# A change to a kernel

A Trainium2 kernel in raw Bass. Each change is traced through the code before it is run; then its result is given, and at the end why.

## The inputs

From the reference program:

~~~python
D_MODEL = 1024
BATCH = 1
SEQ = 256
DEPTH = 1
SC_WIDTH = D_MODEL
CONV_K = 3
GMLP_WIDTH = D_MODEL
GMLP_GROUPS = 8
GMLP_GROUP_DIM = GMLP_WIDTH // GMLP_GROUPS
CHUNK = 128
N_EXPERTS = 32
TOP_K = 4
D_FF = D_MODEL
SWIGLU_LIMIT = 7.0
SWIGLU_ALPHA = 1.702
MOE_BLOCK = 256
NORM_EPS = 1e-6
D_IN = 3 * SC_WIDTH + 2 * GMLP_WIDTH + 2 * D_MODEL
kernel_name = "hybrid_conv_gmlp_moe_adaln_trunk"
_drawn_inputs = setup_inputs
def setup_inputs(seed: int = 0) -> dict:
    key = jax.random.key(seed)
    ks = jax.random.split(key, 19)
    def nrm(k, shape, std):
        return jax.random.normal(k, shape, jnp.float32) * std
    return {
        "x": nrm(ks[0], (BATCH, SEQ, D_MODEL), 1.0),
        "c": nrm(ks[1], (BATCH, D_MODEL), 1.0),
        "w_ada": nrm(ks[2], (DEPTH, D_MODEL, 6 * D_MODEL), 0.5 * D_MODEL ** -0.5),
        "b_ada": nrm(ks[3], (DEPTH, 6 * D_MODEL), 0.1),
        "norm_mix_g": 1.0 + nrm(ks[4], (DEPTH, D_MODEL), 0.05),
        "w_in": nrm(ks[5], (DEPTH, D_MODEL, D_IN), D_MODEL ** -0.5),
        "conv_w": nrm(ks[6], (DEPTH, CONV_K, SC_WIDTH), CONV_K ** -0.5),
        "w_spatial": nrm(ks[7], (DEPTH, GMLP_GROUPS, CHUNK, CHUNK), CHUNK ** -0.5),
        "b_spatial": 1.0 + nrm(ks[8], (DEPTH, GMLP_GROUPS, CHUNK), 0.1),
        "ln_v_g": 1.0 + nrm(ks[9], (DEPTH, GMLP_WIDTH), 0.05),
        "w_out": nrm(ks[10], (DEPTH, D_MODEL, D_MODEL), D_MODEL ** -0.5),
        "norm_ffn_g": 1.0 + nrm(ks[11], (DEPTH, D_MODEL), 0.05),
        "router_w": nrm(ks[12], (DEPTH, D_MODEL, N_EXPERTS), D_MODEL ** -0.5),
        "router_b": nrm(ks[13], (DEPTH, N_EXPERTS), 0.01),
        "w_gate_up": nrm(ks[14], (DEPTH, N_EXPERTS, D_MODEL, 2 * D_FF), D_MODEL ** -0.5),
        "b_gate_up": nrm(ks[15], (DEPTH, N_EXPERTS, 2 * D_FF), 0.02),
        "w_down": nrm(ks[16], (DEPTH, N_EXPERTS, D_FF, D_MODEL), D_FF ** -0.5),
        "b_down": nrm(ks[17], (DEPTH, N_EXPERTS, D_MODEL), 0.02),
        "final_norm_g": 1.0 + nrm(ks[18], (D_MODEL,), 0.05),
    }
def setup_inputs(seed=0):
    import zlib
    import numpy as np
    out = dict(_drawn_inputs(seed))
    spreads = {}
    factors = {'b_spatial': 3.601, 'ln_v_g': 6.097, 'router_b': 11.754, 'b_gate_up': 8.0, 'b_down': 8.0}
    for name, (base, spread) in spreads.items():
        noise = np.random.default_rng([zlib.crc32(name.encode()), seed]).standard_normal(out[name].shape)
        drawn = base * np.exp(spread * noise) if base else spread * noise
        out[name] = __import__('jax').numpy.asarray(drawn.astype(out[name].dtype))
    for name, factor in factors.items():
        out[name] = (out[name] * factor).astype(out[name].dtype)
    return out
~~~

## The kernel

This version passes the check below. Parts that the changes do not touch are left out, as marked.

~~~python
import concourse.bass as bass
from concourse import mybir
from contextlib import ExitStack
def hybrid_trunk(nc, x_in, c_in, w_ada, b_ada, norm_mix_g, w_in, conv_w, w_spatial, b_spatial, ln_v_g,
                 w_out, norm_ffn_g, router_w, router_b, w_gate_up, b_gate_up, w_down, b_down,
                 final_norm_g, out):
    f32r = mybir.dt.float32r
    f32, i32, u32, bf16 = mybir.dt.float32, mybir.dt.int32, mybir.dt.uint32, mybir.dt.bfloat16
    ALU, ACT, AX = mybir.AluOpType, mybir.ActivationFunctionType, mybir.AxisListType
    ds = bass.ds
    P = 128
    DEPTH, D, D_IN = w_in.shape
    T = x_in.shape[1]
    E = router_w.shape[2]
    FF = w_down.shape[2]
    NG = w_spatial.shape[1]
    TOP_K = 4
    LIMIT, ALPHA, EPS = 7.0, 1.702, 1e-6
    TA = T // P
    KT = D // P
    HALF = 512
    NH = D // HALF
    CAP = 32
    MAXR = T // CAP
    NQ = P // CAP
    QC = D // NQ
    KQ = QC // P
    ALL_ROUNDS = T * TOP_K // CAP + E
    PARTS = 3
    QW = HALF // P
    assert DEPTH == 1 and T == 2 * P and D == 2 * HALF and FF == D and NG == KT and E == 32
    SC_X, SC_B, SC_C, U_, V_, GATE_A, GATE_B = range(7)
    SECTIONS = [SC_C, SC_X, SC_B, GATE_A, U_, GATE_B]
    NS = len(SECTIONS)
    UW = KT * HALF
    RING = 3
    SLOTS = 10
    SPLITS = 2
# ... lines 39 to 48 left out
    NU = len(units)
    ctx = ExitStack()
    with ctx:
        def sb(name, shape, dt=f32):
            return ctx.enter_context(nc.sbuf_tensor(name, shape, dt))
        def sem(name):
            return ctx.enter_context(nc.semaphore(name))
        with ExitStack() as early:
            def sb1(name, shape, dt=f32):
                return early.enter_context(nc.sbuf_tensor(name, shape, dt))
# ... lines 59 to 68 left out
        W = sb("W", [P, SLOTS * UW])
        hT = sb("hT", [P, KT, T])
        mT = sb("mT", [P, KT, T])
        x_sb = sb("x_sb", [P, TA, D])
        HV = sb("HV", [P, TA, D])
        mod = sb("mod", [P, 3, HALF])
        EW = sb("EW", [P, 3 * HALF])
# ... lines 76 to 81 left out
        stat = sb("stat", [P, 64])
        rounds = sb("rounds", [1, E], i32)
        def slot(n, k=1):
            return W[:, n * UW:(n + k) * UW]
# ... lines 86 to 110 left out
        b_dn = EW[:, 0:2 * HALF]
        part = EW[:, 2 * HALF:2 * HALF + T]
        wT = EW[:, 2 * HALF + T:2 * HALF + 2 * T]
# ... lines 114 to 125 left out
        def w_half(n, rows_):
            return slot(n, 2).rearrange("p (k n) -> p k n", k=KT)[:, rows_, :]
        PAIRS = SLOTS // 2
        GATE, UP, DOWN = range(3)
        TURN = PAIRS
        TURNS = (E - 2) // TURN
        assert TURNS * TURN + 2 == E
        def block_slot(b):
            return 2 * (0, 4, 1, 2, 3)[b % PAIRS]
        def block_uses(b):
            return b // PAIRS + 1
        work = mT[:, :, :].rearrange("p k t -> p (k t)")
        S = work[:, 0:256].rearrange("p (a s) -> p a s", a=TA)
# ... lines 139 to 143 left out
        wts4 = work[:, 1280:1280 + TA * P].rearrange("p (a n) -> p a n", a=TA)
        sel = work[:, 1536:1536 + P].rearrange("p (j s) -> p j s", j=4)
        work2 = hT[:, :, :].rearrange("p k t -> p (k t)")
        yw = work2[:, 0:QC]
        yr = work2[:, QC:2 * QC]
        yp = work2[:, 2 * QC:2 * QC + PARTS * QC // 2].bitcast(bf16).rearrange("p (m n) -> p m n", m=PARTS)
        ST = work2[:, 4 * QC:4 * QC + T // 2].bitcast(bf16)
        gs, sg, ua = EW[:, 0:QC], EW[:, HALF:HALF + QC], EW[:, 2 * HALF:2 * HALF + QC]
        gfin = slot(block_slot(3 * (E - 2) + UP))[:, 0:D]
        B = [ctx.enter_context(nc.psum_tensor(f"B{n}", [P, HALF], f32)) for n in range(8)]
        Yb = B[0:NQ]
        G, Ub, Db, Xb = B[4], B[5], B[6], B[7]
        ranks = B[4][:, 0:3 * E]
        s_x = sem("s_x"); s_rows = sem("s_rows"); s_bada = sem("s_bada"); s_bada_rest = sem("s_bada_rest"); s_first = sem("s_first"); s_gffn = sem("s_gffn")
# ... lines 158 to 164 left out
        act_step = sem("act_step")
# ... lines 166 to 168 left out
        mod_ready = sem("mod_ready"); modT_done = sem("modT_done")
# ... lines 170 to 180 left out
        fs_row = sem("fs_row"); fs_done = sem("fs_done"); fh_done = sem("fh_done")
        fhT_done = sem("fhT_done"); fhT_ready = sem("fhT_ready"); shl_done = sem("shl_done"); shl_ready = sem("shl_ready"); h2_ready = sem("h2_ready"); h2T_done = sem("h2T_done"); h2T_act = sem("h2T_act"); h2T_dve = sem("h2T_dve")
        part_done = sem("part_done"); part_ready = sem("part_ready"); lg_done = sem("lg_done")
        top_ready = sem("top_ready"); exp_done = sem("exp_done"); mask_ready = sem("mask_ready")
        wts_ready = sem("wts_ready"); rank_done = sem("rank_done"); wT_done = sem("wT_done")
        wT_ready = sem("wT_ready"); table_ready = sem("table_ready"); y_zero = sem("y_zero"); pos_moved = sem("pos_moved"); over_ready = sem("over_ready")
        y_open = sem("y_open"); dn_zero = sem("dn_zero"); yw_ready = sem("yw_ready"); st_ready = sem("st_ready"); y_cut = sem("y_cut"); y_rest = sem("y_rest")
        s_block = [[sem(f"s_block{r}{q}") for q in range(4)] for r in range(PAIRS)]
        s_ready = sem("s_ready"); sw_ready = sem("sw_ready"); sel_ready = sem("sel_ready")
        gathered = sem("gathered"); hg_ready = sem("hg_ready"); hTg_done = sem("hTg_done")
        hTg_ready = sem("hTg_ready"); gate_done = sem("gate_done"); gmin_ready = sem("gmin_ready")
        sig_ready = sem("sig_ready"); gs_ready = sem("gs_ready"); swT_done = sem("swT_done")
        swT_ready = sem("swT_ready"); up_done = sem("up_done"); clip_done = sem("clip_done")
        act_ready = sem("act_ready"); actT_done = sem("actT_done"); actT_ready = sem("actT_ready")
        down_done = sem("down_done"); y_ready = sem("y_ready"); released = sem("released")
        y_all = sem("y_all"); gf_done = sem("gf_done"); gf_sb = sem("gf_sb"); x3_ready = sem("x3_ready")
        x3_sq = sem("x3_sq"); x3_var = sem("x3_var"); x3_std = sem("x3_std"); o_ready = sem("o_ready")
        ba = b_ada[0].rearrange("(i j n) -> j i n", i=3, j=4)
        ada_v = w_ada[0].rearrange("(q k p) n -> q p k n", k=2, p=P)
        in_v = w_in[0].rearrange("(k p) n -> p k n", p=P)
# ... lines 201 to 203 left out
        SS, VAR, STD, RST = 0, 4, 6, 8
        VS, NMU, VSS, VVAR, VSTD, VRST = 10, 14, 16, 18, 20, 22
        SS2, VAR2, STD2, RST2 = 24, 30, 32, 34
        SS3, VAR3, STD3, RST3 = 36, 42, 44, 46
        WARM = 49
        WSL = 48
        dve_order = [(h, s, b) for h in range(NH) for s in SECTIONS if s not in (SC_C, U_) for b in range(2)]
        def dve_bank(h, s, b):
            return dve_order.index((h, s, b)) + 1
        act_order = [(h, s, b) for h in range(NH) for s in SECTIONS if s in (SC_C, GATE_A, U_, GATE_B) for b in range(2)]
        def act_bank(h, s, b):
            return act_order.index((h, s, b)) + 1
        def raw_slot(n):
            return raw[:, (n % RING) * UW:(n % RING + 1) * UW]
        def product_done(eng, j):
            if j < NH:
                eng.wait_ge(v_done, TA * (j + 1))
            elif j < NH + NH * NS:
                eng.wait_ge(sec_done, 2 * (j - NH) + 2)
            else:
                eng.wait_ge(mix_done, TA * (j - NH - NH * NS + 1))
        def part_of(t, c):
            k = KT // SPLITS
            return t[:, c * k:(c + 1) * k, :]
        block = ctx.enter_context(nc.Block())
        @block.sync
        def _(sp):
# ... lines 231 to 270 left out
            def load(b, e, qs=range(4)):
                src = (gu_v[e, :, :, :, 0:FF], gu_v[e, :, :, :, FF:2 * FF], dn_v[e, :, :, :, :])[b % 3]
                for q in qs:
                    sp.dma_start(w_half(block_slot(b), slice(2 * q, 2 * q + 2)), src[q]).then_inc(s_block[b % PAIRS][q], 16)
# ... lines 275 to 293 left out
            with sp.Fori(0, TURNS) as i:
                for b in range(PAIRS, PAIRS + 3 * TURN):
                    sp.wait_ge(released, 3 * TURN * i + b - PAIRS + 1)
                    load(b, TURN * i + b // 3)
            b = 3 * E - 1
            sp.wait_ge(released, b - PAIRS + 1)
            load(b, E - 1)
            sp.wait_ge(released, 3 * (E - 2) + UP + 1)
            sp.dma_start(gfin, final_norm_g[:].partition_broadcast(P)).then_inc(s_gfin, 16)
            for a in range(TA):
                sp.wait_ge(o_ready, NH * (a + 1))
                sp.dma_start(out[0, a * P:(a + 1) * P, :], x_sb[:, a, :]).then_inc(s_out, 16)
            sp.wait_ge(s_out, 16 * TA)
        @block.gpsimd
        def _(pool):
            done = [0]
            def one(ins, signal):
                ins.then_inc(pool_step, 1)
                done[0] += 1
                pool.wait_ge(pool_step, done[0])
                if signal is not None:
                    pool.nop().then_inc(signal, 1)
            G_ = nc.gpsimd
            one(G_.memset(ident[:, :], 0.0), None)
            one(G_.affine_select(out=ident[:, :], in_=ident[:, :], compare_op=ALU.not_equal, fill=1.0,
                                 base=0, pattern=[[-1, P]], channel_multiplier=1), c_ident)
            one(G_.iota(iota[:, :], pattern=[[1, CAP]], base=0, channel_multiplier=0,
                        allow_small_or_imprecise_dtypes=True), c_iota)
            pool.wait_ge(s_ws, 16)
            one(G_.affine_select(out=ws_nat, in_=ws_nat, compare_op=ALU.is_ge, fill=0.0,
                                 base=0, pattern=[[0, NG], [-1, P]], channel_multiplier=1), ws_masked)
            pool.wait_ge(cols_ready, 1)
            one(G_.memset(b_dn[E:2 * E, :], 0.0), None)
            one(G_.memset(b_dn[2 * E:4 * E, :], 0.0), dn_zero)
            one(G_.memset(below, 1.0), None)
            one(G_.affine_select(out=below, in_=below, compare_op=ALU.is_gt, fill=0.0,
                                 base=0, pattern=[[1, P]], channel_multiplier=-1), None)
            one(G_.memset(ones, 1.0), None)
            one(G_.memset(stack, 0.0), None)
            for j in range(4):
                v = stack[32 * j:32 * j + 32, :]
                one(G_.affine_select(out=v, in_=v, compare_op=ALU.not_equal, fill=1.0,
                                     base=0, pattern=[[-1, E]], channel_multiplier=1), c_late if j == 3 else None)
            pool.wait_ge(lg_done, 1)
            one(G_.memset(yp, 0.0), y_zero)
            one(G_.memset(ST, 0.0), y_zero)
            pool.nop().then_inc(yw_ready, 1)
            pool.nop().then_inc(y_ready, 1)
            pool.nop().then_inc(swT_ready, 1)
            pool.nop().then_inc(st_ready, 1)
        @block.scalar
        def _(act):
            A = nc.scalar.activation
# ... lines 347 to 349 left out
            for a in range(TA):
                A(junk[a], x_sb[:, a, :], ACT.Square, accum_out=stat[:, SS + a:SS + a + 1]).then_inc(x_sq, 1)
            act.wait_ge(x_var, 1)
            A(stat[:, STD:STD + TA], stat[:, VAR:VAR + TA], ACT.Sqrt).then_inc(x_std, 1)
            act.wait_ge(cols_ready, 1)
            A(cT, cols[:, 4 * KT:5 * KT], ACT.Silu).then_inc(silu_done, 1)
            def split_high(j, cs=range(SPLITS)):
                n = split_units[j]
                src = raw_slot(n).rearrange("p (k n) -> p k n", k=KT)
                for c in cs:
                    if j == 0 and c == 0:
                        act.wait_ge(s_first, 16)
                    else:
                        act.wait_ge(s_slot[n % RING], 16 * (n // RING + 1))
                    if j >= 2 and c == 0:
                        product_done(act, j - 2)
                    A(part_of(wh[j % 2], c), part_of(src, c), ACT.Copy).then_inc(split_h, 1)
# ... lines 367 to 390 left out
            def m_high(h, b):
                act.wait_ge(m_sum, 2 * h + b + 1)
                A(mh[:, 4 * h + 2 * b:4 * h + 2 * b + 2, :], accB[:, 2 * b:2 * b + 2, :], ACT.Copy).then_inc(mh_ready, 1)
# ... lines 394 to 455 left out
            def one_round(last=False):
                n = act.snap(rnd, min_val=0, max_val=ALL_ROUNDS)
                act.wait_ge(gmin_ready, n + 1)
                A(sg, gs, ACT.Sigmoid, scale=ALPHA).then_inc(sig_ready, 1)
                if not last:
                    act.wait_ge(gathered, n + 2)
                    A(hg, Db[:, 0:QC], ACT.Copy).then_inc(hg_ready, 1)
                act.wait_ge(actT_done, n + 1)
                A(actT, Xb[:, 0:QC].rearrange("p (q s) -> p q s", q=KQ), ACT.Copy).then_inc(actT_ready, 1)
                act.wait_ge(swT_done, n + 1)
                A(SwT, Ub[:, 0:T], ACT.Copy, accum_out=stat[:, WSL:WSL + 1]).then_inc(swT_ready, 1)
                act.wait_ge(down_done, n + 1)
                act.wait_ge(swT_ready, n + 2)
                A(yw, Db[:, 0:QC], ACT.Copy, scale=stat[:, WSL:WSL + 1]).then_inc(yw_ready, 1)
                act.reg_add(rnd, rnd, 1)
            def expert(e, last=False):
                more = act.value_load(rounds[0:1, ds(e, 1)], min_val=0, max_val=MAXR - 1)
                with act.If(more > 0):
                    with act.Fori(0, more):
                        one_round()
                one_round(last)
# ... lines 477 to 479 left out
                    expert(TURN * i + r)
            expert(E - 2)
            expert(E - 1, last=True)
            for h in range(NH):
                act.wait_ge(gf_done, h + 1)
                A(HV[:, 0, h * HALF:(h + 1) * HALF], B[4 + h][:, :], ACT.Copy).then_inc(gf_sb, 1)
            for n in range(TA * NH):
                act.wait_ge(x3_ready, n + 1)
                a, h = n // NH, n % NH
                A(EW[:, HALF * (n % 2):HALF * (n % 2) + HALF], x_sb[:, a, h * HALF:(h + 1) * HALF], ACT.Square,
                  accum_out=stat[:, SS3 + 2 * a + h:SS3 + 2 * a + h + 1]).then_inc(x3_sq, 1)
                act.wait_ge(x3_sq, n + 1)
                if n % NH == NH - 1:
                    act.wait_ge(x3_var, a + 1)
                    A(stat[:, STD3 + a:STD3 + a + 1], stat[:, VAR3 + a:VAR3 + a + 1], ACT.Sqrt).then_inc(x3_std, 1)
        @block.vector
        def _(dve):
            V = nc.vector
            steps = [0]
            def step(ins):
                steps[0] += 1
                ins.then_inc(dve_step, 1)
                dve.wait_ge(dve_step, steps[0])
            dve.wait_ge(x_sq, TA)
            V.tensor_scalar(stat[:, VAR:VAR + TA], stat[:, SS:SS + TA], 1.0 / D, EPS, ALU.mult, ALU.add).then_inc(x_var, 1)
            dve.wait_ge(x_std, 1)
            step(V.reciprocal(stat[:, RST:RST + TA], stat[:, STD:STD + TA]))
# ... lines 507 to 512 left out
            def add_bias(i):
                if i == 0:
                    dve.wait_ge(s_bada, 64)
                if i == 1:
                    dve.wait_ge(s_bada_rest, 64)
                dve.wait_ge(ada_used, 4 * (i + 1))
                V.tensor_tensor(mod[:, i, :], B[7][:, :], mod[:, i, :], ALU.add).then_inc(mod_ready, 1)
# ... lines 520 to 531 left out
            def split_low(j, cs=range(SPLITS)):
                src = raw_slot(split_units[j]).rearrange("p (k n) -> p k n", k=KT)
                for c in cs:
                    dve.wait_ge(split_h, SPLITS * j + c + 1)
                    V.tensor_tensor(part_of(wl[j % 2], c), part_of(src, c), part_of(wh[j % 2], c).bitcast(f32), ALU.subtract).then_inc(split_l, 1)
# ... lines 537 to 558 left out
            def tiles(bank):
                return bank[:, :].rearrange("p (t n) -> p t n", n=T)
            def m_low(h, b):
                dve.wait_ge(mh_ready, 2 * h + b + 1)
                t2 = slice(4 * h + 2 * b, 4 * h + 2 * b + 2)
                V.tensor_tensor(ml[:, t2, :], accB[:, 2 * b:2 * b + 2, :], mh[:, t2, :].bitcast(f32), ALU.subtract).then_inc(m_ready, 1)
            dve.wait_ge(s_bs, 16)
            for h in range(NH):
                for n, s in enumerate(SECTIONS):
                    for b in range(2):
# ... lines 569 to 604 left out
                        elif s == GATE_B:
                            dve.wait_ge(sec_act, act_bank(h, s, b))
                            V.tensor_tensor(accC[:, two, :], accC[:, two, :], tiles(sig), ALU.mult).then_inc(sec_dve, 1)
                            dve.wait_ge(sec_dve, dve_bank(h, s, b))
                            V.tensor_tensor(accB[:, two, :], accB[:, two, :], accC[:, two, :], ALU.add).then_inc(m_sum, 1)
                    if s == U_:
                        add_bias(1 + h)
# ... lines 612 to 615 left out
            V.tensor_copy(shm.rearrange("p (j q) -> p j q", j=NH), st_[:, 2:4, :, 0]).then_inc(fhT_ready, 1)
            dve.wait_ge(s_gffn, 16 * NH)
            dve.wait_ge(mod_ready, 3)
            V.scalar_tensor_tensor(mod[0:64, 2, :], mod[0:64, 2, :], 1.0, gffn, ALU.add, ALU.mult).then_inc(fs_row, 1)
            dve.wait_ge(fs_row, 1)
            for n in range(TA * NH):
                a, h = n % TA, n // TA
                cs = slice(h * HALF, (h + 1) * HALF)
                dve.wait_ge(mix_done, n + 1)
                dve.wait_ge(gm_sb, h + 1)
                step(V.tensor_tensor(HV[:, a, cs], B[n][:, :], gate[h], ALU.mult))
                V.tensor_tensor(x_sb[:, a, cs], x_sb[:, a, cs], HV[:, a, cs], ALU.add).then_inc(x2_ready, 1)
                dve.wait_ge(x2_ready, n + 1)
                dve.wait_ge(fs_done, h + 1)
                V.tensor_tensor(HV[:, a, cs], x_sb[:, a, cs], B[6 + h][:, :], ALU.mult).then_inc(xs_ready, 1)
                if n == TA - 1:
                    dve.wait_ge(shl_done, 1)
# ... lines 633 to 640 left out
            def h_norm(h, a):
                cs = slice(h * HALF, (h + 1) * HALF)
                dve.wait_ge(fh_done, h + 1)
                V.scalar_tensor_tensor(HV[:, a, cs], HV[:, a, cs], stat[:, RST2 + a:RST2 + a + 1], B[4 + h][:, :], ALU.mult, ALU.add).then_inc(h2_ready, 1)
# ... lines 645 to 674 left out
            def select(e):
                for a in range(TA):
                    V.tensor_scalar(S[:, a, :].rearrange("p (g s) -> p g s", g=NQ), iota[:, :].unsqueeze(1).broadcast_to([P, NQ, CAP]),
                                    pos[:, a, ds(e, 1)], None, ALU.is_equal).then_inc(s_ready, 1)
            def select_weighted(e):
                for a in range(TA):
                    V.tensor_scalar(Sw[:, a, :].rearrange("p (g s) -> p g s", g=NQ), iota[:, :].unsqueeze(1).broadcast_to([P, NQ, CAP]),
                                    pos[:, a, ds(e, 1)], wts[:, a, ds(e, 1)], ALU.is_equal, ALU.mult).then_inc(sw_ready, 1)
            def select_bias(e):
                V.tensor_copy(sel, ident[:, ds(4 * e, 4)].unsqueeze(2).broadcast_to([P, 4, CAP])).then_inc(sel_ready, 1)
# ... lines 685 to 702 left out
            def one_round(e, follower, last=False):
                n = dve.snap(rnd, min_val=0, max_val=ALL_ROUNDS)
                if not last:
                    dve.wait_ge(sw_ready, TA * n + TA)
                    V.tensor_scalar(pos[:, :, ds(e, 1)], pos[:, :, ds(e, 1)], -float(CAP), None, ALU.add).then_inc(pos_moved, 1)
                    dve.wait_ge(gathered, n + 1)
                    dve.wait_ge(pos_moved, n + 1)
                    select(follower)
                dve.wait_ge(gate_done, n + 1)
                V.tensor_scalar(gs, G[:, 0:QC], LIMIT, None, ALU.min).then_inc(gmin_ready, 1)
                dve.wait_ge(sig_ready, n + 1)
                V.tensor_tensor(gs, gs, sg, ALU.mult).then_inc(gs_ready, 1)
                dve.wait_ge(up_done, n + 1)
                V.tensor_scalar(ua, Ub[:, 0:QC], LIMIT, -LIMIT, ALU.min, ALU.max).then_inc(clip_done, 1)
                dve.wait_ge(gs_ready, n + 1)
                dve.wait_ge(clip_done, n + 1)
                V.scalar_tensor_tensor(ua, ua, 1.0, gs, ALU.add, ALU.mult).then_inc(act_ready, 1)
                if not last:
                    dve.wait_ge(hTg_done, n + 2)
                    V.tensor_copy(hTg, G[:, 0:QC].rearrange("p (q s) -> p q s", q=KQ)).then_inc(hTg_ready, 1)
                    dve.wait_ge(swT_done, n + 1)
                    select_weighted(follower)
                    if follower is not e:
                        select_bias(follower)
                dve.wait_ge(swT_ready, n + 2)
                V.tensor_scalar(ST, SwT, 0.0, None, ALU.not_equal).then_inc(st_ready, 1)
                dve.wait_ge(yw_ready, n + 2)
                V.tensor_copy(yp[:, 0, :], yw).then_inc(y_cut, 1)
                dve.wait_ge(y_cut, 2 * n + 1)
                V.tensor_tensor(yr, yw, yp[:, 0, :], ALU.subtract).then_inc(y_rest, 1)
                dve.wait_ge(y_rest, n + 1)
                V.tensor_copy(yp[:, 1, :], yr).then_inc(y_cut, 1)
                dve.wait_ge(y_cut, 2 * n + 2)
                V.tensor_tensor(yp[:, 2, :], yr, yp[:, 1, :], ALU.subtract).then_inc(y_ready, 1)
                dve.reg_add(rnd, rnd, 1)
            def expert(e, last=False):
                more = dve.value_load(rounds[0:1, ds(e, 1)], min_val=0, max_val=MAXR - 1)
                with dve.If(more > 0):
                    with dve.Fori(0, more):
                        one_round(e, e)
                one_round(e, e + 1, last)
            with dve.Fori(0, TURNS) as i:
                for r in range(TURN):
                    expert(TURN * i + r)
            expert(E - 2)
            expert(E - 1, last=True)
            dve.wait_ge(y_all, 1)
            for a in range(TA):
                for g in range(NQ):
                    cs = slice(g * QC, (g + 1) * QC)
                    dve.wait_ge(gf_sb, NH if a else g * QC // HALF + 1)
                    step(V.tensor_tensor(HV[:, 1, cs], Yb[g][:, a * QC:(a + 1) * QC], HV[:, 0, cs], ALU.mult))
                    ins = V.tensor_tensor(x_sb[:, a, cs], x_sb[:, a, cs], HV[:, 1, cs], ALU.add)
                    if g % 2:
                        ins.then_inc(x3_ready, 1)
                        dve.wait_ge(x3_ready, NH * a + g // 2 + 1)
                    else:
                        step(ins)
            for a in range(TA):
                v, s_ = stat[:, VAR3 + a:VAR3 + a + 1], SS3 + 2 * a
                dve.wait_ge(x3_sq, NH * (a + 1))
                step(V.tensor_tensor(v, stat[:, s_:s_ + 1], stat[:, s_ + 1:s_ + 2], ALU.add))
                V.tensor_scalar(v, v, 1.0 / D, EPS, ALU.mult, ALU.add).then_inc(x3_var, 1)
                dve.wait_ge(x3_std, a + 1)
                step(V.reciprocal(stat[:, RST3 + a:RST3 + a + 1], stat[:, STD3 + a:STD3 + a + 1]))
                dve.wait_ge(s_gfin, 16)
                for h in range(NH):
                    cs = slice(h * HALF, (h + 1) * HALF)
                    V.scalar_tensor_tensor(x_sb[:, a, cs], x_sb[:, a, cs], stat[:, RST3 + a:RST3 + a + 1],
                                           gfin[:, cs], ALU.mult, ALU.mult).then_inc(o_ready, 1)
        @block.tensor
        def _(pe):
            M = nc.tensor.matmul
            TR = nc.tensor.transpose
            def arrived(n):
                pe.wait_ge(s_slot[n % RING], 16 * (n // RING + 1))
            def split_ready(j, k):
                if k % (KT // SPLITS) == 0:
                    pe.wait_ge(split_l, SPLITS * j + k // (KT // SPLITS) + 1)
            def product(o, k, left, right):
                for n, (i, j) in enumerate(((0, 0), (0, 1), (1, 0))):
                    t = M(o, left[i], right[j], start=(k == 0 and n == 0), stop=(k == KT - 1 and n == 2))
                return t
# ... lines 786 to 832 left out
            def spatial(c):
                if c == 0:
                    pe.wait_ge(v_ready, TA)
                    pe.wait_ge(v_gelu, TA * NH)
                else:
                    pe.wait_ge(sp_used, c)
                for g in (2 * c, 2 * c + 1):
                    for a in range(TA):
                        o = T * (g % 2) + P * a
                        t = M(B[6][:, o:o + P], HV[:, a, g * P:(g + 1) * P], wsT[:, g, :], start=True, stop=True)
                t.then_inc(sp_done, 1)
# ... lines 844 to 872 left out
            def spread(dst, i, j, signal):
                M(dst[:, :], ident[:, 32 * j:32 * j + 1].broadcast_to([P, P]), mod[:, i, :], start=True, stop=True).then_inc(signal, 1)
            def turn_x(h, a):
                for q in range(QW):
                    k = QW * h + q
                    t = TR(B[TA * h + a][:, P * q:P * q + P], HV[:, a, k * P:(k + 1) * P], ident[:, :])
                t.then_inc(h2T_done, 1)
            def route(ks):
                for k in ks:
                    j = k % 4
                    t = M(B[6][32 * j:32 * j + 32, 0:T], rw[:, k, :], hT[:, k, :], start=(k < 4), stop=(k >= 4))
                return t
# ... lines 885 to 887 left out
            for h in range(NH):
                j = NH + NS * NH + h
                for ks in (range(0, KT - 2), range(KT - 2, KT)):
# ... lines 891 to 904 left out
                        for q in range(QW):
                            t = TR(B[6][:, P * q:P * q + P], mod[:, 1, P * q:P * q + P], ident[:, :])
                        t.then_inc(fhT_done, 1)
                    if h == NH - 1 and ks[0] == 0:
                        pe.wait_ge(xs_ready, TA)
                        for a in range(TA):
                            turn_x(0, a)
# ... lines 912 to 916 left out
                if h == 0:
                    pe.wait_ge(fs_row, 1)
                    pe.wait_ge(fhT_ready, 1)
                    for i in range(NH):
                        spread(B[6 + i], 2, i, fs_done)
                    pe.wait_ge(gm_sb, NH)
                    for i in range(NH):
# ... lines 924 to 942 left out
            M(ranks[:, 2 * E:3 * E], ones, mask[:, 0, :], start=True, stop=False)
            M(ranks[:, 2 * E:3 * E], ones, mask[:, 1, :], start=False, stop=True).then_inc(rank_done, 1)
            def gather():
                for a in range(TA):
                    for g in range(NQ):
                        t = M(Db[CAP * g:CAP * g + CAP, 0:QC], S[:, a, CAP * g:CAP * g + CAP], HV[:, a, g * QC:(g + 1) * QC],
                              start=(a == 0), stop=(a == TA - 1))
                t.then_inc(gathered, 1)
            def turn(dst, src, signal):
                for q in range(KQ):
                    t = TR(dst[:, P * q:P * q + P], src[:, P * q:P * q + P], ident[:, :])
                t.then_inc(signal, 1)
            def open_sum(g):
                for a in range(TA):
                    M(Yb[g][:, a * QC:(a + 1) * QC], wT[:, a * P:(a + 1) * P], b_dn[:, g * QC:(g + 1) * QC],
                      start=(a == 0), stop=True, skip_group_check=True)
            pe.wait_ge(s_ready, TA)
            pe.wait_ge(h2_ready, TA * NH)
            gather()
# ... lines 962 to 966 left out
            pe.wait_ge(table_ready, 1)
            turn(G, hg, hTg_done)
            pe.wait_ge(wT_ready, 1)
            pe.wait_ge(s_bdn, 16)
            pe.wait_ge(dn_zero, 1)
            for g in range(NQ):
                open_sum(g)
            pe.wait_ge(y_zero, 2)
            pe.wait_ge(s_bgu, 16)
            rnd = pe.alloc_register("pe_round")
            pe.reg_mov(rnd, 0)
            def stream(dst, src, b, uses, first):
                for k in range(KT):
                    if k % 2 == 0:
                        pe.wait_ge(s_block[b % PAIRS][k // 2], 16 * uses)
                    for g in range(NQ):
                        t = M(dst[CAP * g:CAP * g + CAP, 0:QC], src[:, k % KQ, CAP * (k // KQ):CAP * (k // KQ) + CAP],
                              w_half(block_slot(b), k)[:, g * QC:(g + 1) * QC], start=(first and k == 0), stop=(k == KT - 1))
                return t
            def bias(dst, j0):
                ts = [M(dst[CAP * g:CAP * g + CAP, 0:QC], sel[:, j0 + g // 2, :], b_gu[:, QC * (g % 2):QC * (g % 2) + QC],
                        start=True, stop=False) for g in range(NQ)]
                return ts[0]
            def scatter():
                for a in range(TA):
                    for m in range(PARTS):
                        for g in range(NQ):
                            rows_ = slice(CAP * g, CAP * g + CAP)
                            t = M(Yb[g][:, a * QC:(a + 1) * QC], ST[rows_, a * P:(a + 1) * P], yp[rows_, m, :],
                                  start=False, stop=True, skip_group_check=True)
                return t
            def one_round(e, b, turns, done, last=False):
                n = pe.snap(rnd, min_val=0, max_val=ALL_ROUNDS)
                uses = [3 * turns + block_uses(b + i) for i in range(3)]
                pe.wait_ge(sel_ready, e + 1)
                pe.wait_ge(hTg_ready, n + 1)
                bias(G, 0)
                stream(G, hTg, b + GATE, uses[GATE], False).then_inc(gate_done, 1)
                pe.wait_ge(swT_ready, n + 1)
                t = bias(Ub, 2)
                if done:
                    t.then_inc(released, 1)
                stream(Ub, hTg, b + UP, uses[UP], False).then_inc(up_done, 1)
                if not last:
                    pe.wait_ge(yw_ready, n + 1)
                    pe.wait_ge(s_ready, TA * n + 2 * TA)
                    gather()
                pe.wait_ge(y_ready, n + 1)
                pe.wait_ge(st_ready, n + 1)
                t = scatter()
                if done:
                    t.then_inc(released, 1)
                pe.wait_ge(act_ready, n + 1)
                turn(Xb, ua, actT_done)
                if not last:
                    pe.wait_ge(hg_ready, n + 2)
                    turn(G, hg, hTg_done)
                pe.wait_ge(sw_ready, TA * n + TA)
                for a in range(TA):
                    t = TR(Ub[:, a * P:(a + 1) * P], Sw[:, a, :], ident[:, :])
                t.then_inc(swT_done, 1)
                pe.wait_ge(actT_ready, n + 1)
                stream(Db, actT, b + DOWN, uses[DOWN], True).then_inc(down_done, 1)
                if done:
                    pe.wait_ge(down_done, n + 1)
                    pe.nop().then_inc(released, 1)
                pe.reg_add(rnd, rnd, 1)
            def expert(e, b, turns, last=False):
                more = pe.value_load(rounds[0:1, ds(e, 1)], min_val=0, max_val=MAXR - 1)
                with pe.If(more > 0):
                    with pe.Fori(0, more):
                        one_round(e, b, turns, False)
                one_round(e, b, turns, True, last)
# ... lines 1040 to 1042 left out
            expert(E - 2, 0, TURNS)
            expert(E - 1, 3, TURNS, last=True)
            n = pe.snap(rnd, min_val=0, max_val=ALL_ROUNDS)
            pe.wait_ge(swT_ready, n + 1)
            for j in range(NH):
                spread(B[4 + j], 2, 2 + j, gf_done)
            pe.wait_ge(y_ready, n + 1)
            pe.wait_ge(st_ready, n + 1)
            scatter().then_inc(y_all, 1)
_INS = ["x", "c", "w_ada", "b_ada", "norm_mix_g", "w_in", "conv_w", "w_spatial", "b_spatial", "ln_v_g",
        "w_out", "norm_ffn_g", "router_w", "router_b", "w_gate_up", "b_gate_up", "w_down", "b_down",
        "final_norm_g"]
def kernel(**inputs):
# ... lines 1056 to 1061 left out
    for name in _INS:
        a = _np.ascontiguousarray(inputs[name])
        arrays[f"in_{name}_dram"] = a
        args.append(nc.dram_tensor(f"in_{name}_dram", a.shape, _mybir.dt.from_np(a.dtype), kind="ExternalInput").ap())
    shape = tuple(inputs["x"].shape)
    args.append(nc.dram_tensor("out_0_dram", shape, _mybir.dt.float32, kind="ExternalOutput").ap())
# ... lines 1068 to 1071 left out
~~~

## The check

Each version is built for the chip and then run in the instruction-level simulator with its race detector on. The run must end, and the outputs must be finite and agree with the reference within bounds. A version can fail by a data race, a semaphore race, a deadlock, NaN or inf, wrong values, a read of memory that it has not written, or a refusal by the build. The simulator fills memory that was never written with NaN and refuses most reads of bytes that still belong to an earlier tile. The race detector takes semaphore waits and drains, with what follows from them, as order. Queue order serves between TensorE's matmuls and transposes, except in the row-tile case below; on another engine it does not order a compute instruction's write after an earlier compute instruction's read, whatever the distance. It also counts as data races, when nothing orders them, two engines on one PSUM bank and 32-partition quadrant, reads included; two matmuls from different row tiles of one tiling mode into one bank and quadrant; and two Pool instructions in which different Q7 cores both read or both write the same 16 partitions, the cores being counted from each operand's start partition. A wait on an engine's compute instruction covers its earlier compute instructions. Most reads of SBUF or PSUM bytes last written under another tensor's name are refused, padding included.

## Change 1, to the kernel above

~~~diff
--- before.py
+++ after.py
@@ -144,14 +144,16 @@
         wts4 = work[:, 1280:1280 + TA * P].rearrange("p (a n) -> p a n", a=TA)
         sel = work[:, 1536:1536 + P].rearrange("p (j s) -> p j s", j=4)
         work2 = hT[:, :, :].rearrange("p k t -> p (k t)")
+        gfq = work[:, 1664:1664 + QC]
         yw = work2[:, 0:QC]
         yr = work2[:, QC:2 * QC]
-        yp = work2[:, 2 * QC:2 * QC + PARTS * QC // 2].bitcast(bf16).rearrange("p (m n) -> p m n", m=PARTS)
+        yp = work2[:, 2 * QC:3 * QC].bitcast(bf16).rearrange("p (m n) -> p m n", m=2)
         ST = work2[:, 4 * QC:4 * QC + T // 2].bitcast(bf16)
+        ys = work2[0:PARTS * CAP, 5 * QC:7 * QC].bitcast(bf16)
         gs, sg, ua = EW[:, 0:QC], EW[:, HALF:HALF + QC], EW[:, 2 * HALF:2 * HALF + QC]
         gfin = slot(block_slot(3 * (E - 2) + UP))[:, 0:D]
         B = [ctx.enter_context(nc.psum_tensor(f"B{n}", [P, HALF], f32)) for n in range(8)]
-        Yb = B[0:NQ]
+        Yb = [B[0:NH], B[NH:2 * NH]]
         G, Ub, Db, Xb = B[4], B[5], B[6], B[7]
         ranks = B[4][:, 0:3 * E]
         s_x = sem("s_x"); s_rows = sem("s_rows"); s_bada = sem("s_bada"); s_bada_rest = sem("s_bada_rest"); s_first = sem("s_first"); s_gffn = sem("s_gffn")
@@ -184,7 +186,7 @@
         top_ready = sem("top_ready"); exp_done = sem("exp_done"); mask_ready = sem("mask_ready")
         wts_ready = sem("wts_ready"); rank_done = sem("rank_done"); wT_done = sem("wT_done")
         wT_ready = sem("wT_ready"); table_ready = sem("table_ready"); y_zero = sem("y_zero"); pos_moved = sem("pos_moved"); over_ready = sem("over_ready")
-        y_open = sem("y_open"); dn_zero = sem("dn_zero"); yw_ready = sem("yw_ready"); st_ready = sem("st_ready"); y_cut = sem("y_cut"); y_rest = sem("y_rest")
+        dn_zero = sem("dn_zero"); yw_ready = sem("yw_ready"); st_ready = sem("st_ready"); y_cut = sem("y_cut"); y_rest = sem("y_rest"); y_moved = sem("y_moved"); y_low = sem("y_low"); gf_used = sem("gf_used")
         s_block = [[sem(f"s_block{r}{q}") for q in range(4)] for r in range(PAIRS)]
         s_ready = sem("s_ready"); sw_ready = sem("sw_ready"); sel_ready = sem("sel_ready")
         gathered = sem("gathered"); hg_ready = sem("hg_ready"); hTg_done = sem("hTg_done")
@@ -192,9 +194,9 @@
         sig_ready = sem("sig_ready"); gs_ready = sem("gs_ready"); swT_done = sem("swT_done")
         swT_ready = sem("swT_ready"); up_done = sem("up_done"); clip_done = sem("clip_done")
         act_ready = sem("act_ready"); actT_done = sem("actT_done"); actT_ready = sem("actT_ready")
-        down_done = sem("down_done"); y_ready = sem("y_ready"); released = sem("released")
-        y_all = sem("y_all"); gf_done = sem("gf_done"); gf_sb = sem("gf_sb"); x3_ready = sem("x3_ready")
-        x3_sq = sem("x3_sq"); x3_var = sem("x3_var"); x3_std = sem("x3_std"); o_ready = sem("o_ready")
+        down_done = sem("down_done"); released = sem("released")
+        y_all = sem("y_all"); gf_done = sem("gf_done"); x3_ready = sem("x3_ready")
+        x3_sq = sem("x3_sq"); x3_var = sem("x3_var"); x3_std = sem("x3_std"); o_ready = sem("o_ready"); xg_ready = sem("xg_ready"); oa_ready = sem("oa_ready"); rst_ready = sem("rst_ready")
         ba = b_ada[0].rearrange("(i j n) -> j i n", i=3, j=4)
         ada_v = w_ada[0].rearrange("(q k p) n -> q p k n", k=2, p=P)
         in_v = w_in[0].rearrange("(k p) n -> p k n", p=P)
@@ -301,8 +303,8 @@
             sp.wait_ge(released, 3 * (E - 2) + UP + 1)
             sp.dma_start(gfin, final_norm_g[:].partition_broadcast(P)).then_inc(s_gfin, 16)
             for a in range(TA):
-                sp.wait_ge(o_ready, NH * (a + 1))
-                sp.dma_start(out[0, a * P:(a + 1) * P, :], x_sb[:, a, :]).then_inc(s_out, 16)
+                sp.wait_ge((oa_ready, o_ready)[a], NH)
+                sp.dma_start(out[0, a * P:(a + 1) * P, :], HV[:, a, :]).then_inc(s_out, 16)
             sp.wait_ge(s_out, 16 * TA)
         @block.gpsimd
         def _(pool):
@@ -335,10 +337,11 @@
                 one(G_.affine_select(out=v, in_=v, compare_op=ALU.not_equal, fill=1.0,
                                      base=0, pattern=[[-1, E]], channel_multiplier=1), c_late if j == 3 else None)
             pool.wait_ge(lg_done, 1)
-            one(G_.memset(yp, 0.0), y_zero)
+            one(G_.memset(ys, 0.0), y_zero)
             one(G_.memset(ST, 0.0), y_zero)
             pool.nop().then_inc(yw_ready, 1)
-            pool.nop().then_inc(y_ready, 1)
+            pool.nop().then_inc(y_moved, 2 * NQ)
+            pool.nop().then_inc(y_low, NQ)
             pool.nop().then_inc(swT_ready, 1)
             pool.nop().then_inc(st_ready, 1)
         @block.scalar
@@ -464,9 +467,10 @@
                 A(actT, Xb[:, 0:QC].rearrange("p (q s) -> p q s", q=KQ), ACT.Copy).then_inc(actT_ready, 1)
                 act.wait_ge(swT_done, n + 1)
                 A(SwT, Ub[:, 0:T], ACT.Copy, accum_out=stat[:, WSL:WSL + 1]).then_inc(swT_ready, 1)
-                act.wait_ge(down_done, n + 1)
-                act.wait_ge(swT_ready, n + 2)
-                A(yw, Db[:, 0:QC], ACT.Copy, scale=stat[:, WSL:WSL + 1]).then_inc(yw_ready, 1)
+                for m in range(2):
+                    act.wait_ge(y_cut, 2 * n + m + 1)
+                    for g in range(NQ):
+                        A(ys[CAP * m:CAP * m + CAP, g * QC:(g + 1) * QC], yp[CAP * g:CAP * g + CAP, m, :], ACT.Copy).then_inc(y_moved, 1)
                 act.reg_add(rnd, rnd, 1)
             def expert(e, last=False):
                 more = act.value_load(rounds[0:1, ds(e, 1)], min_val=0, max_val=MAXR - 1)
@@ -480,18 +484,20 @@
                     expert(TURN * i + r)
             expert(E - 2)
             expert(E - 1, last=True)
-            for h in range(NH):
-                act.wait_ge(gf_done, h + 1)
-                A(HV[:, 0, h * HALF:(h + 1) * HALF], B[4 + h][:, :], ACT.Copy).then_inc(gf_sb, 1)
+            A(stat[:, WARM:WARM + 1], stat[:, VVAR:VVAR + 1], ACT.Sqrt).then_inc(act_step, 1)
             for n in range(TA * NH):
                 act.wait_ge(x3_ready, n + 1)
                 a, h = n // NH, n % NH
                 A(EW[:, HALF * (n % 2):HALF * (n % 2) + HALF], x_sb[:, a, h * HALF:(h + 1) * HALF], ACT.Square,
                   accum_out=stat[:, SS3 + 2 * a + h:SS3 + 2 * a + h + 1]).then_inc(x3_sq, 1)
                 act.wait_ge(x3_sq, n + 1)
-                if n % NH == NH - 1:
-                    act.wait_ge(x3_var, a + 1)
-                    A(stat[:, STD3 + a:STD3 + a + 1], stat[:, VAR3 + a:VAR3 + a + 1], ACT.Sqrt).then_inc(x3_std, 1)
+            act.wait_ge(x3_var, 1)
+            A(stat[:, STD3:STD3 + TA], stat[:, VAR3:VAR3 + TA], ACT.Sqrt).then_inc(x3_std, 1)
+            act.wait_ge(rst_ready, 1)
+            for h in range(NH):
+                cs = slice(h * HALF, (h + 1) * HALF)
+                act.wait_ge(xg_ready, h + 1)
+                A(HV[:, 0, cs], HV[:, 0, cs], ACT.Copy, scale=stat[:, RST3:RST3 + 1]).then_inc(oa_ready, 1)
         @block.vector
         def _(dve):
             V = nc.vector
@@ -618,6 +624,12 @@
             dve.wait_ge(mod_ready, 3)
             V.scalar_tensor_tensor(mod[0:64, 2, :], mod[0:64, 2, :], 1.0, gffn, ALU.add, ALU.mult).then_inc(fs_row, 1)
             dve.wait_ge(fs_row, 1)
+            dve.wait_ge(s_bdn, 16)
+            for h in range(NH):
+                dve.wait_ge(gf_done, h + 1)
+                step(V.tensor_tensor(b_dn[0:E, h * HALF:(h + 1) * HALF], b_dn[0:E, h * HALF:(h + 1) * HALF], B[7 - h][0:E, :], ALU.mult))
+                for g in (2 * h, 2 * h + 1):
+                    V.tensor_copy(gfq[CAP * g:CAP * g + CAP, :], B[7 - h][CAP * g:CAP * g + CAP, (g % 2) * QC:(g % 2) * QC + QC]).then_inc(gf_used, 1)
             for n in range(TA * NH):
                 a, h = n % TA, n // TA
                 cs = slice(h * HALF, (h + 1) * HALF)
@@ -726,6 +738,8 @@
                         select_bias(follower)
                 dve.wait_ge(swT_ready, n + 2)
                 V.tensor_scalar(ST, SwT, 0.0, None, ALU.not_equal).then_inc(st_ready, 1)
+                dve.wait_ge(down_done, n + 1)
+                V.scalar_tensor_tensor(yw, Db[:, 0:QC], stat[:, WSL:WSL + 1], gfq, ALU.mult, ALU.mult).then_inc(yw_ready, 1)
                 dve.wait_ge(yw_ready, n + 2)
                 V.tensor_copy(yp[:, 0, :], yw).then_inc(y_cut, 1)
                 dve.wait_ge(y_cut, 2 * n + 1)
@@ -733,7 +747,9 @@
                 dve.wait_ge(y_rest, n + 1)
                 V.tensor_copy(yp[:, 1, :], yr).then_inc(y_cut, 1)
                 dve.wait_ge(y_cut, 2 * n + 2)
-                V.tensor_tensor(yp[:, 2, :], yr, yp[:, 1, :], ALU.subtract).then_inc(y_ready, 1)
+                for g in range(NQ):
+                    rows_ = slice(CAP * g, CAP * g + CAP)
+                    V.tensor_tensor(ys[2 * CAP:3 * CAP, g * QC:(g + 1) * QC], yr[rows_, :], yp[rows_, 1, :], ALU.subtract).then_inc(y_low, 1)
                 dve.reg_add(rnd, rnd, 1)
             def expert(e, last=False):
                 more = dve.value_load(rounds[0:1, ds(e, 1)], min_val=0, max_val=MAXR - 1)
@@ -746,30 +762,24 @@
                     expert(TURN * i + r)
             expert(E - 2)
             expert(E - 1, last=True)
-            dve.wait_ge(y_all, 1)
-            for a in range(TA):
-                for g in range(NQ):
-                    cs = slice(g * QC, (g + 1) * QC)
-                    dve.wait_ge(gf_sb, NH if a else g * QC // HALF + 1)
-                    step(V.tensor_tensor(HV[:, 1, cs], Yb[g][:, a * QC:(a + 1) * QC], HV[:, 0, cs], ALU.mult))
-                    ins = V.tensor_tensor(x_sb[:, a, cs], x_sb[:, a, cs], HV[:, 1, cs], ALU.add)
-                    if g % 2:
-                        ins.then_inc(x3_ready, 1)
-                        dve.wait_ge(x3_ready, NH * a + g // 2 + 1)
-                    else:
-                        step(ins)
-            for a in range(TA):
-                v, s_ = stat[:, VAR3 + a:VAR3 + a + 1], SS3 + 2 * a
-                dve.wait_ge(x3_sq, NH * (a + 1))
-                step(V.tensor_tensor(v, stat[:, s_:s_ + 1], stat[:, s_ + 1:s_ + 2], ALU.add))
-                V.tensor_scalar(v, v, 1.0 / D, EPS, ALU.mult, ALU.add).then_inc(x3_var, 1)
-                dve.wait_ge(x3_std, a + 1)
-                step(V.reciprocal(stat[:, RST3 + a:RST3 + a + 1], stat[:, STD3 + a:STD3 + a + 1]))
-                dve.wait_ge(s_gfin, 16)
+            for a in range(TA):
+                dve.wait_ge(y_all, a + 1)
                 for h in range(NH):
                     cs = slice(h * HALF, (h + 1) * HALF)
-                    V.scalar_tensor_tensor(x_sb[:, a, cs], x_sb[:, a, cs], stat[:, RST3 + a:RST3 + a + 1],
-                                           gfin[:, cs], ALU.mult, ALU.mult).then_inc(o_ready, 1)
+                    V.tensor_tensor(x_sb[:, a, cs], x_sb[:, a, cs], Yb[a][h][:, :], ALU.add).then_inc(x3_ready, 1)
+            dve.wait_ge(s_gfin, 16)
+            dve.wait_ge(x3_ready, TA * NH)
+            V.tensor_tensor(HV[:, 0, 0:HALF], x_sb[:, 0, 0:HALF], gfin[:, 0:HALF], ALU.mult).then_inc(xg_ready, 1)
+            dve.wait_ge(x3_sq, TA * NH)
+            step(V.tensor_tensor(stat[:, VAR3:VAR3 + TA], stat[:, SS3:SS3 + 4:2], stat[:, SS3 + 1:SS3 + 4:2], ALU.add))
+            V.tensor_scalar(stat[:, VAR3:VAR3 + TA], stat[:, VAR3:VAR3 + TA], 1.0 / D, EPS, ALU.mult, ALU.add).then_inc(x3_var, 1)
+            V.tensor_tensor(HV[:, 0, HALF:D], x_sb[:, 0, HALF:D], gfin[:, HALF:D], ALU.mult).then_inc(xg_ready, 1)
+            dve.wait_ge(x3_std, 1)
+            V.reciprocal(stat[:, RST3:RST3 + TA], stat[:, STD3:STD3 + TA]).then_inc(rst_ready, 1)
+            dve.wait_ge(rst_ready, 1)
+            for h in range(NH):
+                cs = slice(h * HALF, (h + 1) * HALF)
+                V.scalar_tensor_tensor(HV[:, 1, cs], x_sb[:, 1, cs], stat[:, RST3 + 1:RST3 + 2], gfin[:, cs], ALU.mult, ALU.mult).then_inc(o_ready, 1)
         @block.tensor
         def _(pe):
             M = nc.tensor.matmul
@@ -905,6 +915,7 @@
                         for q in range(QW):
                             t = TR(B[6][:, P * q:P * q + P], mod[:, 1, P * q:P * q + P], ident[:, :])
                         t.then_inc(fhT_done, 1)
+                        spread(B[7], 2, 2, gf_done)
                     if h == NH - 1 and ks[0] == 0:
                         pe.wait_ge(xs_ready, TA)
                         for a in range(TA):
@@ -917,6 +928,8 @@
                 if h == 0:
                     pe.wait_ge(fs_row, 1)
                     pe.wait_ge(fhT_ready, 1)
+                    spread(B[6], 2, 3, gf_done)
+                    pe.wait_ge(gf_used, NQ)
                     for i in range(NH):
                         spread(B[6 + i], 2, i, fs_done)
                     pe.wait_ge(gm_sb, NH)
@@ -952,10 +965,9 @@
                 for q in range(KQ):
                     t = TR(dst[:, P * q:P * q + P], src[:, P * q:P * q + P], ident[:, :])
                 t.then_inc(signal, 1)
-            def open_sum(g):
-                for a in range(TA):
-                    M(Yb[g][:, a * QC:(a + 1) * QC], wT[:, a * P:(a + 1) * P], b_dn[:, g * QC:(g + 1) * QC],
-                      start=(a == 0), stop=True, skip_group_check=True)
+            def open_sum(a, h):
+                M(Yb[a][h][:, :], wT[:, a * P:(a + 1) * P], b_dn[:, h * HALF:(h + 1) * HALF],
+                  start=True, stop=True, skip_group_check=True)
             pe.wait_ge(s_ready, TA)
             pe.wait_ge(h2_ready, TA * NH)
             gather()
@@ -967,10 +979,11 @@
             pe.wait_ge(table_ready, 1)
             turn(G, hg, hTg_done)
             pe.wait_ge(wT_ready, 1)
-            pe.wait_ge(s_bdn, 16)
+            pe.wait_ge(gf_used, NQ)
             pe.wait_ge(dn_zero, 1)
-            for g in range(NQ):
-                open_sum(g)
+            for a in range(TA):
+                for h in range(NH):
+                    open_sum(a, h)
             pe.wait_ge(y_zero, 2)
             pe.wait_ge(s_bgu, 16)
             rnd = pe.alloc_register("pe_round")
@@ -987,14 +1000,18 @@
                 ts = [M(dst[CAP * g:CAP * g + CAP, 0:QC], sel[:, j0 + g // 2, :], b_gu[:, QC * (g % 2):QC * (g % 2) + QC],
                         start=True, stop=False) for g in range(NQ)]
                 return ts[0]
-            def scatter():
+            def scatter(signal=None):
                 for a in range(TA):
-                    for m in range(PARTS):
-                        for g in range(NQ):
-                            rows_ = slice(CAP * g, CAP * g + CAP)
-                            t = M(Yb[g][:, a * QC:(a + 1) * QC], ST[rows_, a * P:(a + 1) * P], yp[rows_, m, :],
-                                  start=False, stop=True, skip_group_check=True)
+                    for h in range(NH):
+                        t = M(Yb[a][h][:, :], ST[0:PARTS * CAP, a * P:(a + 1) * P], ys[:, h * HALF:(h + 1) * HALF],
+                              start=False, stop=True, skip_group_check=True)
+                    if signal is not None:
+                        t.then_inc(signal, 1)
                 return t
+            def wait_outputs(n):
+                pe.wait_ge(y_moved, 2 * NQ * n + 2 * NQ)
+                pe.wait_ge(y_low, NQ * n + NQ)
+                pe.wait_ge(st_ready, n + 1)
             def one_round(e, b, turns, done, last=False):
                 n = pe.snap(rnd, min_val=0, max_val=ALL_ROUNDS)
                 uses = [3 * turns + block_uses(b + i) for i in range(3)]
@@ -1011,8 +1028,7 @@
                     pe.wait_ge(yw_ready, n + 1)
                     pe.wait_ge(s_ready, TA * n + 2 * TA)
                     gather()
-                pe.wait_ge(y_ready, n + 1)
-                pe.wait_ge(st_ready, n + 1)
+                wait_outputs(n)
                 t = scatter()
                 if done:
                     t.then_inc(released, 1)
@@ -1043,12 +1059,8 @@
             expert(E - 2, 0, TURNS)
             expert(E - 1, 3, TURNS, last=True)
             n = pe.snap(rnd, min_val=0, max_val=ALL_ROUNDS)
-            pe.wait_ge(swT_ready, n + 1)
-            for j in range(NH):
-                spread(B[4 + j], 2, 2 + j, gf_done)
-            pe.wait_ge(y_ready, n + 1)
-            pe.wait_ge(st_ready, n + 1)
-            scatter().then_inc(y_all, 1)
+            wait_outputs(n)
+            scatter(y_all)
 _INS = ["x", "c", "w_ada", "b_ada", "norm_mix_g", "w_in", "conv_w", "w_spatial", "b_spatial", "ln_v_g",
         "w_out", "norm_ffn_g", "router_w", "router_b", "w_gate_up", "b_gate_up", "w_down", "b_down",
         "final_norm_g"]
~~~

### Trace

1. Inventory, in diff order.
- Views: `gfq` is `work` (tensor `mT`) columns 1664:1920. `yp` shrinks to two planes (`work2` 512:768). `ys` is `work2[0:96, 1280:1792]` as bf16, 96 x 1024. `Yb` becomes [[B0,B1],[B2,B3]].
- Semaphores: `y_open`, `y_ready`, `gf_sb` go. `y_moved`, `y_low`, `gf_used`, `xg_ready`, `oa_ready`, `rst_ready` come.
- sync: output is sent from `HV`, gated by `oa_ready` or `o_ready`.
- gpsimd: memset of `ys`; priming of `y_moved` by 8 and `y_low` by 4.
- scalar: the `yw` copy becomes eight moves `yp` -> `ys` per round. The tail loses the gf copies, gets a warm-up Sqrt, one Sqrt for both halves, and the scaled copy of half 0.
- vector: early fold of the gate into `b_dn` and `gfq`; `yw` computed from `Db`; four low-part writes; new tail.
- tensor: `spread(B[7], 2, 2, gf_done)` after the `fhT_done` transposes; `spread(B[6], 2, 3, gf_done)` after `fs_row`; `open_sum(a, h)`; 96-row `scatter`; `wait_outputs`.

2. Views. `sel` ends at 1536+128 = 1664, so `gfq` starts exactly behind it and ends at 1920 of 2048. In `work2`: `yw` 0:256, `yr` 256:512, `yp` 512:768, `ST` 1024:1152, `ys` 1280:1792 of 2048. These printed views do not overlap. Other views of `mT` and `hT` lie in lines left out.

3. Round-loop handshakes. Can round 0 start? The primes give `y_moved` = 8 and `y_low` = 4, and `wait_outputs(0)` asks 8, 4 and `st_ready` 1. Round 0 then adds 8 and 4, so `wait_outputs(1)` asks 16 and 8, which is met. Middle trip n = 10: 88 and 44, supplied by the prime plus ten rounds. Final call at n = N: 8N+8 and 4N+4, supplied by prime plus N rounds. Could ACT's increments meet the first wait in place of the prime? ACT's moves wait on `y_cut`, which follows `yw`, which follows `down_done`, which PE issues after scatter 0. Closed by `dve.wait_ge(down_done, n + 1)`.

4. Is `ys` overwritten while scatter reads it? Round n's moves follow `down_done` n+1. The TensorE page says matmuls complete in program order, and scatter of that round comes before the down stream, so its reads are over. The low writes stand behind the same wait.

Is `yp` overwritten while ACT still reads it? Round n+1's `yp[:, 0, :]` comes after `swT_ready` n+3, which ACT issues after its round-n moves; a wait on a compute instruction covers its engine's earlier compute instructions. `yr` and `yw` are DVE-only and ordered by `y_rest`, `y_cut` and `yw_ready`. `stat[:, WSL]` is rewritten in round n+1 by ACT, after ACT waited `y_cut` of round n, hence after `yw` read it. Clean.

5. Operands. `V.tensor_tensor(ys[64:96, ...], yr[rows_, :], yp[rows_, 1, :])` has both inputs starting in the same quadrant 32g, so the two-input hazard is absent. `yw` has one PSUM input. Scatter takes 96 rows of `ST` and `ys`; `ST` rows 0:96 must carry three copies of the 32 slots, and `Sw` repeats `iota` over four groups, so rows 0:32, 32:64 and 64:96 hold the same selection. The three parts therefore add. Column g*256 of `ys` receives column block g, and `yw` row 32g+s carries block g, as `gather` and `stream` arrange. `gfq` scales row group g by gate block g: bank `B[7-h]`, column (g%2)*256. That matches.

6. Final tail. `y_all` reaches 1 then 2 from scatter; DVE adds B0/B1 then B2/B3 and gives `x3_ready` 1 to 4. The x3 order is (a, h), as ACT expects. `HV[:, 0, :]` is overwritten only after `y_all`, which follows the last gather. `SS3:SS3+4:2` picks 36 and 38, the odd slice 37 and 39. `xg_ready` 1 and 2 match ACT's `h + 1`. The wait on `x3_var` covers both halves. The reuse of EW by the Squares is untouched. Nothing found here.

7. The early gate spread. The new line is `spread(B[7], 2, 2, gf_done)`, placed straight after
`t.then_inc(fhT_done, 1)`.
Its body is `M(dst[:, :], ident[:, 32 * j:32 * j + 1].broadcast_to([P, P]), mod[:, i, :], ...)` with i = 2, j = 2. The moving operand is `mod[:, 2, :]` on all 128 partitions; only row 64 contributes, but rows 0 to 63 are read too.

Who writes those rows? DVE has
`V.scalar_tensor_tensor(mod[0:64, 2, :], mod[0:64, 2, :], 1.0, gffn, ALU.add, ALU.mult).then_inc(fs_row, 1)`.
Is that write before or after the read? Its waits are `s_gffn` and `mod_ready` 3, and in DVE order it follows the `shm` copy, the consumer of the `fhT_done` transposes. None of these is a PE signal later than `fhT_done`. The spread is issued after that transpose, so a wait on `fhT_done` does not cover it.

Does PE wait for the write instead? `pe.wait_ge(fs_row, 1)` stands in `if h == 0:`, below the new spread; the second new spread, into B6, is behind it and safe. An unseen `fs_row` wait ahead of the transposes would make a circle, since the write follows the `shm` copy that needs them.

Does DVE wait for the spread? Its first `gf_done` wait follows the write: `dve.wait_ge(fs_row, 1)`, `dve.wait_ge(s_bdn, 16)`, then `dve.wait_ge(gf_done, h + 1)`. So a TensorE read of `mod[0:64, 2, :]` and a VectorE write of it have no order in either direction. The value of gate row 64 is unaffected, since rows 0:64 are multiplied by zero. The fault is one of ordering only.

8. Remaining place: `gfq` sits in `mT`. DVE writes it before the loop that waits `mix_done`, while the second mixing product (h = 1) is still to come. Whether `mT` then holds an operand of that product rests on view lines left out, so this stays open. Rows of the B7 and B6 spreads are read by DVE before `gf_used`, and PE waits `gf_used` 4 before re-spreading those banks, so the banks are ordered. `b_dn` rows 0:32 are scaled after `s_bdn`, and `open_sum` waits `gf_used`; each `b_dn` half is written ahead of its two copies with `step`, so that is covered.

9. Weighing. Round counts, `ys` reuse, operand rules and the tail hold as printed. The one printed fault is step 7: the moved-forward spread reads all of `mod[:, 2, :]` while `fs_row`'s update writes partitions 0:64 with no semaphore between. It is met in the modulation stage, before any expert round, on every schedule in the detector's sense of order. The forecast is a data race; the `mT` question of step 8 could only add a second fault.

Verdict before the run: it fails with a data race (chance of passing: 7 in 100).

### Result

The version failed with a data race.

~~~text
RaceCondition: Single-core race (core 0)
WRITE(mod) without proper synchronization with prior op READ(mod) which is PE instruction #1432, but this WRITE is only synchronized with PE instructions through #1431.
Prior Instruction I-4359 :  PE Matmult out=[dt.float32@B7_set:[[512, 128], [1, 512]]] in=[dt.float32@mod_set+1024:[[1536, 128], [1, 512]], dt.float32@ident_set+64:[[128, 128], [0, 128]]] start_tensor_calc=True stop_tensor_calc=True tile_size=(128, 128) tile_position=(0, 0)  update:S[gf_done]++1
Current Instruction I-1678 : DVE TensorScalarPtr wait:S[mod_ready]>=3 out=[dt.float32@mod_set+1024:[[1536, 64], [1, 512]]] in=[dt.float32@mod_set+1024:[[1536, 64], [1, 512]], 1, dt.float32@EW_set+1024:[[1536, 64], [1, 512]]] op0=AluOpType.add reverse0=False op1=AluOpType.mult reverse1=False apply_transpose=False is_tensor_scalar_addr=False is_scalar_tensor_tensor=True is_tensor_tensor_scan=False negate_second_output=False  update:S[fs_row]++1
~~~

## Trying a fix

Step 7 found this fault. PE Matmult I-4359 (#1432, `update:S[gf_done]++1`) is its spread into B7, and DVE I-1678 its `fs_row` write, ordered only through #1431. The repair must place a wait for `gf_done` 1 before that write.

~~~diff
--- before.py
+++ after.py
@@ -623,4 +623,5 @@
             dve.wait_ge(s_gffn, 16 * NH)
             dve.wait_ge(mod_ready, 3)
+            dve.wait_ge(gf_done, 1)
             V.scalar_tensor_tensor(mod[0:64, 2, :], mod[0:64, 2, :], 1.0, gffn, ALU.add, ALU.mult).then_inc(fs_row, 1)
             dve.wait_ge(fs_row, 1)
~~~

The first `gf_done` increment now precedes the write, so the read is over. No circle arises: the B7 spread follows the `fhT_done` transposes and waits for nothing from `fs_row`. The second increment follows PE's `fs_row` wait, so the count of 1 is unambiguous. The remaining risk is a fault hidden behind this one, chiefly `gfq` in `mT` during the second mixing product, whose operands are in lines left out. A pass is somewhat more likely than not. Chance of passing: 72 in 100.

The patched version passed the check.

The pass confirms that `dve.wait_ge(gf_done, 1)` orders the B7 spread before the write, and that `gfq` in `mT`, the risk the forecast named from lines left out, draws no fault from the check; the patched version was not run on a chip. The patch cures the fault and keeps the whole change. It gives up the overlap of that spread with the write. A PE wait for `fs_row` between the transposes and the spread is another place, likely without a circle, so the try's "must" is too strong. That the spread waits for nothing from `fs_row` rested in part on lines left out; the run's end without a deadlock agrees with it.

## Why change 1 failed

The rule is the checker's: between two engines, only semaphore waits and drains, with what follows from them, count as order. In the kernel before the change, the gate spreads ran at the end, far behind PE's `pe.wait_ge(fs_row, 1)`, so that wait ordered them after the write.

By the code, the value on a chip would likely survive (not run): column 64 of an identity matrix multiplies partitions 0 to 63 by zero, and the old and new values there are both finite.

The trace in hindsight. The forecast of a data race was right, and step 7 decided it: it set the read of all of `mod[:, 2, :]` against the write of partitions 0 to 63 and found neither `fs_row` nor `gf_done` between them.

Step 7's link from the `shm` copy to the transposes rested on lines left out; "only synchronized with PE instructions through #1431" agrees with it.

Step 8's doubt about `gfq` in `mT` also rested on left-out lines. The patched version leaves `gfq` where it is and passed, so the check finds no fault there. Recounted: the prime plus ten rounds gives 88 and 44, as step 3 says.

To carry over. When a matmul is moved earlier, look for another engine's write to any partition that it reads, including partitions whose weights are zero, and check that a semaphore wait or a drain, with what follows from it, orders the read and the write.
